# A change to a kernel

A Trainium2 kernel in raw Bass. Each change is traced through the code before it is run; then its result is given, and at the end why.

## The inputs

From the reference program:

~~~python
D_MODEL = 1024
BATCH = 1
SEQ = 256
DEPTH = 2
DEC_BATCH = 8
DEC_SEQ = 1
PAST_LEN = 2048
PAGE_SIZE = 128
S5_WIDTH = D_MODEL // 2
S5_GROUP = 16
S5_GROUPS = S5_WIDTH // S5_GROUP
S5_STATE = 64
GDN_HEAD_DIM = 128
GDN_WIDTH = D_MODEL // 2
GDN_HEADS = GDN_WIDTH // GDN_HEAD_DIM
GDN_CONV = 4
GDN_CHUNK = 64
QKV_WIDTH = 3 * GDN_WIDTH
D_FF = (7 * D_MODEL) // 2
N_EXPERTS = 8
TOP_K = 2
N_DENSE = (DEPTH + 1) // 2
N_MOE = DEPTH // 2
N_MOD = 6
NORM_EPS = 1e-6
L2_EPS = 1e-6
IN_SIZES = (S5_WIDTH, QKV_WIDTH, GDN_WIDTH, GDN_HEADS, GDN_HEADS, D_MODEL, D_MODEL)
IN_COLS = S5_WIDTH + QKV_WIDTH + GDN_WIDTH + 2 * GDN_HEADS + 2 * D_MODEL
kernel_name = 'hybrid_s5_gdn_adaln_moe_step'
~~~

The reference program's inputs, by name, type and shape:

~~~text
x_prompt: float32 [1, 256, 1024]
x_sample: float32 [8, 1, 1024]
c_prompt: float32 [1, 1024]
c_sample: float32 [8, 1024]
state_s5_re: float32 [2, 8, 32, 64]
state_s5_im: float32 [2, 8, 32, 64]
state_gdn: float32 [2, 8, 4, 128, 128]
state_conv: float32 [2, 8, 3, 1536]
g_mix: float32 [2, 1024]
g_ffn: float32 [2, 1024]
g_final: float32 [1024]
w_ada: float32 [2, 1024, 6144]
b_ada: float32 [2, 6144]
w_in: float32 [2, 1024, 4616]
s5_lambda_re: float32 [2, 32, 64]
s5_lambda_im: float32 [2, 32, 64]
s5_log_dt: float32 [2, 32]
s5_b_re: float32 [2, 32, 64, 16]
s5_b_im: float32 [2, 32, 64, 16]
s5_c_re: float32 [2, 32, 16, 64]
s5_c_im: float32 [2, 32, 16, 64]
s5_d: float32 [2, 512]
w_s5_glu: float32 [2, 512, 2048]
gdn_conv_w: float32 [2, 4, 1536]
gdn_a_log: float32 [2, 4]
gdn_dt_bias: float32 [2, 4]
gdn_norm_w: float32 [2, 128]
w_gdn_out: float32 [2, 512, 1024]
w_out: float32 [2, 1024, 1024]
w_ffn_gate_up: float32 [1, 1024, 7168]
w_ffn_down: float32 [1, 3584, 1024]
w_router: float32 [1, 1024, 8]
b_router: float32 [1, 8]
w_exp_gate_up: float32 [1, 8, 1024, 7168]
w_exp_down: float32 [1, 8, 3584, 1024]
~~~

## The kernel

This version passes the check below. Parts that the changes do not touch are left out, as marked.

~~~python
import math
from contextlib import ExitStack
import numpy as np
import concourse.bass as bass
from concourse import mybir
ALU = mybir.AluOpType
ACT = mybir.ActivationFunctionType
AX = mybir.AxisListType
F32 = mybir.dt.float32
F32R = mybir.dt.float32r
I32 = mybir.dt.int32
P = 128
D = 1024
SEQ = 256
NB = 8
N = SEQ + NB
KD = D // P
DEPTH = 2
S5W = D // 2
G5, C5, ST = 32, 16, 64
UT = S5W // P
JT = G5 * ST // P
HD = 128
NH = 4
QT = 3 * NH
# ... lines 26 to 28 left out
FF = 7 * D // 2
FT = FF // P
NE = 8
CAP = 96
PASSES = -(-N // CAP)
EPS = 1e-6
SLOT = 8
RING = 7
SPL = 4
ADA_T = 6 * D // P
ADA_S = KD * 2
# ... lines 40 to 52 left out
UP_S, DOWN_S = 2 * FT * KD // SLOT, FT * KD // SLOT
FFN_S = UP_S + DOWN_S
MIX0_END = ADA_S * (2 + len(ADA_IN[0])) + MIX_S
# ... lines 56 to 66 stand in the diff
               ("lam_re", JT), ("lam_im", JT), ("log_dt", JT), ("a_log", NH), ("dt_bias", NH), ("g_final", KD),
               ("b_router", NE), ("quad", 4)):
    COLS[_n] = (_at, _w)
    _at += _w
NCOL = _at
MASKS = ["ident", "upper", "strict", "blk", "blkT", "lev0", "lev1", "lev2"]
BASE = 16
def trunk_program(nc, x_in, c_in, cols_in, masks_in, iota_in, sel_in, bpk_in, cpk_in, bt_in, s5s_in, gdn_in, conv_in,
                  wab_in, wr_in, w_in, y_out, s5_out, gdnp_out, gdns_out, conv_out):
    with ExitStack() as ctx:
        def sb(name, shape, dt=F32):
            return ctx.enter_context(nc.sbuf_tensor(name, shape, dt))
        sems = {}
        def sem(name):
            if name not in sems:
                sems[name] = ctx.enter_context(nc.semaphore(name))
            return sems[name]
        xT = sb("xT", [P, KD, N])
        hT = sb("hT", [P, KD, N])
        slab = sb("slab", [P, QT * (3 + N) + QT * N])
        raw = slab[:, 0:QT * (3 + N)].rearrange("p (a b) -> p a b", b=3 + N)
        cv = slab[:, QT * (3 + N):].rearrange("p (a b) -> p a b", b=N)
        arena = sb("arena", [P, 2 * FT * N])
        ring = sb("ring", [P, RING, SLOT * P])
        bpk = sb("bpk", [P, UT, 2, P])
# ... lines 92 to 94 left out
        cols = sb("cols", [P, DEPTH, NCOL])
        masks = sb("masks", [P, len(MASKS), P])
        selw = sb("selw", [P, NE, NE])
        ones = sb("ones", [P, P])
# ... lines 99 to 104 left out
        wab = sb("wab", [P, DEPTH, KD, 2 * NH])
        wr = sb("wr", [P, KD, NE])
        s5o = sb("s5o", [P, JT, 2, 1 + NB])
        uh = sb("uh", [P, UT, N], F32R)
        cvo = sb("cvo", [P, QT, 1 + NB, 3])
# ... lines 110 to 116 left out
        mu = sx[:, 3, :]
# ... lines 118 to 128 left out
        ywt = sb("ywt", [P, 1])
        bank = [ctx.enter_context(nc.psum_tensor(f"bank{b}", [P, 512], F32)) for b in range(8)]
        where = lambda t: nc.lookup_mls(t).memorylocations[0].addr
        arena_at, slab_at = where(arena), where(slab)
        def over(name, shape, base, at, dt=F32R):
            return nc.alloc_sbuf_tensor_at(name, shape, dt, offset=base + 4 * at)
# ... lines 135 to 137 left out
        ident, upper, strict, blk, blkT = (masks[:, i, :] for i in range(5))
        def ar(at, *shape):
            n = int(np.prod(shape))
            v = arena[:, at:at + n]
            if len(shape) == 2:
                return v.rearrange("p (a b) -> p a b", b=shape[1])
            if len(shape) == 3:
                return v.rearrange("p (a b c) -> p a b c", b=shape[1], c=shape[2])
            return v
        B1 = 1024
# ... lines 148 to 164 left out
        s_pr = ar(1 * B1, NH, P)
        s0 = ar(5 * B1, NH * NB, P)
# ... lines 167 to 182 left out
        usplit = [(over(f"uhi{i}", [P, SLOT * P], a, b), over(f"ulo{i}", [P, SLOT * P], c, e))
                  for i, (a, b, c, e) in enumerate(upairs)]
        hth, htl = over("hth", [P, 3, D], slab_at, 0), over("htl", [P, 3, D], where(bpk), 0)
# ... lines 186 to 202 stand in the diff
        full = [sem(f"full{b}") for b in range(8)]
# ... lines 204 to 241 left out
        def mm(pe, out, rhs, start, stop):
            first = stream.blk == 0
# ... lines 244 to 255 left out
        def takes(eng, ins, name):
# ... lines 257 to 281 stand in the diff
                body(e, e, e // 2, e, e % 2, None)
            body.finish(NE)
            eng.wait_ge(sem("cnt_done"), 1)
            most = eng.value_load(cnt[0:1, 0:1])
            with eng.If(most > CAP):
                with eng.Fori(1, PASSES) as a:
                    body.begin(a * (NE + 1), a * (NP + 1), a)
                    with eng.Fori(0, NP) as i:
                        for s in range(2):
                            body(a * NE + i * 2 + s, a * (NE + 1) + i * 2 + s, a * (NP + 1) + i, i * 2 + s, s, a)
# ... lines 292 to 301 stand in the diff
        def place_sem(m):
            p = m % ERING
            return landed[(MIX1_END + p) % RING] if p < RING else landed2[p - RING]
        def place_count(q, m):
            p = m % ERING
            before = len([n for n in range(MIX1_END) if n % RING == (MIX1_END + p) % RING]) if p < RING else 0
            return q * (16 * FFN_S // ERING) + 16 * (before + m // ERING + 1)
# ... lines 309 to 330 left out
        def _(pe):
# ... lines 332 to 349 left out
            def project(name, rhs, kt, readers=1):
                ps = open_bank(pe, name, readers)
# ... lines 352 to 364 stand in the diff
                for slot in range(2):
# ... lines 366 to 405 left out
            def ada_slots(n):
                for _ in range(n):
# ... lines 408 to 410 left out
                    first = True
# ... lines 412 to 432 left out
            def mixer(l):
                if l == 0:
# ... lines 435 to 438 left out
                    pe.wait_ge(ld["masks"], 16)
# ... lines 440 to 443 left out
                def h_tile(k):
                    pe.wait_ge(sem("h_act"), KD * l + k + 1)
                    return hT[:, k, :]
                project(("in", l, 0), h_tile, KD)
# ... lines 448 to 454 stand in the diff
                for m in range(UT):
                    taken(pe, ("in", l, m))
                pe.wait_ge(sem("mu_done"), l + 1)
                ps = open_bank(pe, ("bus", l))
# ... lines 459 to 466 stand in the diff
                    if j % 4 == 1:
# ... lines 468 to 598 left out
            def token_sums(name, squares, n):
                ps = open_bank(pe, name)
# ... lines 601 to 608 stand in the diff
                    return lambda h: cv[:, h, P * c:P * c + P]
                def k(c):
                    return lambda h: cv[:, NH + h, P * c:P * c + P]
# ... lines 612 to 707 left out
            def gdn_samples(l, fill):
# ... lines 709 to 718 left out
                for h in range(NH):
# ... lines 720 to 722 left out
                    if h % 2 == 0:
# ... lines 724 to 731 stand in the diff
                ps = open_bank(pe, name)
                close(pe.matmul(ps[:, 0:hb], ones[:, :], sx[:, 0, 0:hb], start=True, stop=True), name)
# ... lines 734 to 767 left out
            def dense():
# ... lines 769 to 775 left out
                            pe.wait_ge(sem("act_done"), it * (BODY // 2) + f if f >= 2 else it * (BODY // 2 - 1 + f) + 1)
# ... lines 777 to 786 left out
                        pe.wait_ge(sem("down_taken"), m - 1)
# ... lines 788 to 797 left out
                pe.wait_ge(sem("down_taken"), KD)
                stream.pos += FFN_S
            def experts_setup():
                pe.wait_ge(ld["route"], 32)
                pe.wait_ge(sem("h_smp"), 4)
                ps = [open_bank(pe, ("rl", g)) for g in range(3)]
                for k in range(KD):
# ... lines 805 to 812 stand in the diff
# ... lines 813 to 831 left out
            class Experts:
# ... lines 833 to 857 stand in the diff
                        self.gather(i, pg)
# ... lines 859 to 866 stand in the diff
                                pe.wait_ge(sem("ye_done"), g * 2 + m // 4 + 1)
# ... lines 868 to 881 left out
# ... lines 882 to 941 stand in the diff
# ... lines 942 to 950 left out
        def _(sp):
# ... lines 952 to 965 left out
            def mixer_slot(l, n0, n1):
                def wait(n):
                    if n == n1 - 1:
                        filled(sp, ("wo", l, KD - 1))
                    else:
                        sp.wait_ge(used, (MIX0_END - 1) * l + n - n0 + 1)
                return wait
            first = ADA_S + RING
            for n in range(first):
                if n >= RING:
                    sp.wait_ge(used, n - RING + 1)
                sp.dma_start(ring[:, n % RING, :], w_in[n]).then_inc(landed[n % RING], 16)
# ... lines 978 to 984 stand in the diff
            sp.dma_start(wr[:, :, :], wr_in).then_inc(ld["route"], 16)
            segment(first, MIX0_END, lambda n: sp.wait_ge(used, n + 1), "slots_used", first)
            segment(MIX0_END, FFN0_END, mixer_slot(0, 0, MIX0_END), "lo_done", 0)
            segment(FFN0_END, MIX1_END, lambda n: sp.wait_ge(sem("lo_done"), n - MIX0_END + 1), "slots_used", MIX0_END - 1)
            m1 = mixer_slot(1, FFN0_END, MIX1_END)
            for n in range(MIX1_END, MIX1_END + RING):
                m1(n - RING)
                sp.dma_start(ring[:, n % RING, :], w_in[n]).then_inc(landed[n % RING], 16)
            def expert_weights(q, e, s0, s1):
                for s in range(s0, s1):
                    if not (s0 and s < ERING):
                        sp.wait_ge(sem("e_used"), q * FFN_S + (s - ERING + 1))
# ... lines 997 to 1011 left out
        def _(act):
# ... lines 1013 to 1021 left out
            def squares(done=None, n=0):
# ... lines 1023 to 1244 left out
                act.wait_ge(sem("act_done"), it * (BODY // 2) + (f + 1))
                act.activation(sg[:, f % 2, :], bank[2 * (f % 2)][:, 0:N], ACT.Silu).then_inc(sem("silu_done"), 1)
                act.wait_ge(sem("act_done"), it * (BODY // 2) + (f + 2))
# ... lines 1248 to 1271 left out
            for g in range(3):
                m = P if g < 2 else NB
                for half in range(2):
                    name = ("ht", g, half)
                    ps = filled(act, name)
                    gives(act.activation(hth[0:m, g, 512 * half:512 * half + 512], ps[0:m, :], ACT.Copy), name)
            act.wait_ge(sem("sel_done"), 1)
            act.activation(rtx[:, 6:9, :], rtx[:, 6:9, :], ACT.Exp).then_inc(sem("rexp_done"), 1)
# ... lines 1280 to 1316 stand in the diff
            root_next()
            squares("x_ffn", KD)
            root(5)
        @block.vector
        def _(v):
# ... lines 1322 to 1433 left out
            def gain_parts():
                W = [P, JT, 32]
# ... lines 1436 to 1453 left out
            def turned_by(o, x, yn, l, done):
                W = [P, JT, 32]
# ... lines 1456 to 1464 left out
            def s5_table_top(l):
                v.wait_ge(sem("tab_half"), l + 1)
                n = HALF // 2
                W = [P, JT, n]
# ... lines 1469 to 1485 left out
            def s5_direct(l):
                name = ("k0", l)
                ps = filled(v, name)[:, 0:UT * 32].rearrange("p (u s) -> p u s", u=UT)
                W = [P, UT, 4, 32]
# ... lines 1490 to 1498 left out
            def s5_samples(l):
# ... lines 1500 to 1506 stand in the diff
                A = [bc(c_(i).rearrange("p (u a) -> p u a", a=4)[:, :, :, None], W) for i in (12, 13, 16, 17)]
# ... lines 1508 to 1522 left out
                tt(si, b, e, ALU.add)
# ... lines 1524 to 1530 stand in the diff
# ... lines 1531 to 1562 left out
            def conv_samples(l):
                W = [P, QT, NB]
                wv = lambda t: bc(col(l, "conv_w", QT * t, QT)[:, :, None], W)
# ... lines 1566 to 1572 stand in the diff
                    tt(e, src, wv(t), ALU.mult)
# ... lines 1574 to 1580 stand in the diff
# ... lines 1581 to 1625 left out
            def samples_in(l):
# ... lines 1627 to 1630 left out
                W = [NB, NH, NB]
# ... lines 1632 to 1904 left out
            def route():
# ... lines 1906 to 1913 left out
                W = [P, 3, NE, NE]
# ... lines 1915 to 1952 left out
            class Experts:
# ... lines 1954 to 1961 left out
                def choose(self, e, a):
                    for t in range(3):
                        m = P if t < 2 else NB
                        for s in range(2):
                            p1 = pick[0:m, 0, t, bass.ds(e + s, 1)]
# ... lines 1967 to 1995 stand in the diff
                    xs, e, gate = self.samples()
                    v.tensor_tensor(e, acc[:, :, SEQ:N], gate, ALU.mult).then_inc(sem("x_spill"), 1)
                    v.wait_ge(sem("x_spill"), a * (KD + 2) - (KD + 1))
                    v.tensor_tensor(xs, xs, e, ALU.add).then_inc(sem("x_spill"), 1)
                    for k in range(KD):
                        self.onto(k, acc[:, k, 0:SEQ]).then_inc(sem("x_spill"), 1)
# ... lines 2002 to 2008 left out
                def early(self, k):
                    if k == 0:
                        v.wait_ge(sem("down_taken"), (NE + 1) * KD)
                        xs, e, gate = self.samples()
                        d(v.tensor_tensor(e, acc[:, :, SEQ:N], gate, ALU.mult))
# ... lines 2014 to 2020 stand in the diff
                    d(v.tensor_tensor(xs, xs, e, ALU.add))
                    for k in range(KD):
                        v.wait_ge(sem("down_full"), g * KD + (KD + k + 1))
                        self.onto(k, bank[LAST[k]][:, 0:SEQ]).then_inc(sem("x_ffn"), 1)
                    v.wait_ge(sem("x_ffn"), 2 * KD)
                    v.tensor_copy(ini[:, 3:4], e[:, 0, 0:1]).then_inc(sem("down_taken"), KD)
                def spilled(self):
                    pass
                def __call__(self, q, g, pg, e, sub, a):
# ... lines 2030 to 2047 stand in the diff
                        self.weigh(e + 1, a)
                        if sub:
                            self.choose(e + 1, a)
            v.memset(ones[:, :], 1.0).then_inc(sem("ones_done"), 1)
            v.wait_ge(ld["masks"], 16)
            mixer(0)
            def low(m, count):
                v.wait_ge(sem("hi_done"), count)
                v.tensor_tensor(wlo[:, m % SPL, :], ring[:, (low.base + m) % RING, :], whi[:, m % SPL, :].bitcast(F32),
                                ALU.subtract).then_inc(sem("lo_done"), 1)
# ... lines 2058 to 2070 left out
            v.tensor_copy(ini[:, 2:3], rstd[:, 0:1]).then_inc(sem("act_done"), 1)
# ... lines 2072 to 2078 left out
                v.wait_ge(sem("silu_done"), it * (BODY // 2) + (f + 1))
                v.tensor_tensor(sg[:, f % 2, :], sg[:, f % 2, :], bank[2 * (f % 2) + 1][:, 0:N],
                                ALU.mult).then_inc(sem("act_done"), 1)
# ... lines 2082 to 2093 left out
                return bank[4 + m % 2], lambda ins: ins.then_inc(sem("down_taken"), 1)
# ... lines 2095 to 2128 left out
        def _(pool):
            def p(ins):
                then(pool, ins, "p")
            def tables(l):
# ... lines 2133 to 2146 left out
                while n < HALF // 2:
                    W = [P, JT, n]
# ... lines 2149 to 2160 left out
            def layer(l):
# ... lines 2162 to 2166 left out
                for b in range(JT // 2):
# ... lines 2168 to 2174 left out
                    p(pool.tensor_tensor(s4, prot, s4, ALU.subtract))
# ... lines 2176 to 2184 stand in the diff
                pool.tensor_tensor(lg[:, :, :], hT[:, :, :], mg[:, :, :].bitcast(F32), ALU.subtract).then_inc(sem("low_in"), 1)
                for i in range(GATE_S):
# ... lines 2187 to 2191 left out
                    hi, lo = usplit[i % len(usplit)]
# ... lines 2193 to 2199 stand in the diff
                    if h == 2:
                        pool.wait_ge(sem("svn_done"), l + 1)
                    part, eg = s0[:, NB * h:NB * h + NB, :], rowb[:, 0, NB * h:NB * h + NB, None]
# ... lines 2203 to 2207 left out
                pool.dma_start(gdns_out[l], s0).then_inc(sem("gs_out"), 16)
# ... lines 2209 to 2221 left out
            p(pool.memset(dcT[:, :].bitcast(F32), 0.0))
            p(pool.memset(yh[:, :].bitcast(F32), 0.0))
# ... lines 2224 to 2231 stand in the diff
def _slots(blocks):
    n = blocks.shape[0]
    return blocks.reshape(n // SLOT, SLOT, P, P).transpose(0, 2, 1, 3).reshape(n // SLOT, P, SLOT * P)
def _flat(tiles):
    return tiles.reshape(-1, P, P)
def _pairs(w):
    b = _blocks(w)
    h = b.shape[0] // 2
    return _flat(np.stack([b[:h], b[h:]], axis=1))
# ... lines 2241 to 2243 left out
def _const():
# ... lines 2245 to 2252 left out
    masks = np.stack([m[n] for n in MASKS], axis=1).astype(np.float32)
    iota = np.broadcast_to(np.arange(PASSES * CAP, dtype=np.float32), (P, PASSES * CAP)).copy()
    sel = np.broadcast_to((np.arange(NE)[None, :] < np.arange(NE)[:, None]).astype(np.float32), (P, NE, NE)).copy()
    return masks, iota, sel
def layouts(i):
    L = range(DEPTH)
    x = np.concatenate([i["x_prompt"][0], i["x_sample"][:, 0]], axis=0)
    c = np.concatenate([i["c_prompt"], i["c_sample"]], axis=0)
    masks, iota, sel = _const()
    feat = lambda v: v.reshape(-1, P).T
    row = lambda v: np.broadcast_to(v[None, :], (P, v.shape[0]))
    cols = []
    for l in L:
        dt = np.repeat(i["s5_log_dt"][l], ST)
        parts = dict(g_mix=feat(i["g_mix"][l]), g_ffn=feat(i["g_ffn"][l]), b_ada=feat(i["b_ada"][l]),
# ... lines 2268 to 2272 left out
        cols.append(np.concatenate([parts[n] for n in COLS], axis=1))
    cols = np.stack(cols, axis=1)
    bpk = np.zeros((DEPTH, UT, 4, 2, C5, 2, 2, ST), np.float32)
# ... lines 2276 to 2284 left out
    bpk = bpk.reshape(DEPTH, UT, P, 2, P).transpose(0, 2, 1, 3, 4)
# ... lines 2286 to 2290 left out
    wab = np.stack([i["w_in"][l][:, ab:ab + 2 * NH].reshape(KD, P, 2 * NH).transpose(1, 0, 2) for l in L], axis=1)
    wr = i["w_router"][0].reshape(KD, P, NE).transpose(1, 0, 2)
# ... lines 2293 to 2295 left out
    parts = [ada(0, 0)]
    for l in L:
# ... lines 2298 to 2305 left out
        fills, late, at = np.concatenate([w[UT + S5_STEPS:], glu], axis=0), ada(*ADA_LATE[l]), 0
# ... lines 2307 to 2311 left out
        parts += [_slots(_flat(_blocks(i["w_gdn_out"][l]))), _slots(_flat(_blocks(i["w_out"][l])))]
# ... lines 2313 to 2319 stand in the diff
                conv=conv, wab=wab, wr=wr, w=w)
OUTS = {"y": (P, KD, N), "s5": (DEPTH, P, JT, 2, 1 + NB), "gdnp": (DEPTH, P, NH, P), "gdns": (DEPTH, P, NH * NB, P),
        "convo": (DEPTH, P, QT, 1 + NB, 3)}
def kernel(**inputs):
# ... lines 2324 to 2331 left out
    for name, shape in OUTS.items():
# ... lines 2333 to 2339 left out
    cv = r["out_convo"].transpose(0, 3, 4, 2, 1).reshape(DEPTH, 1 + NB, 3, QT * P)
# ... lines 2341 to 2343 left out
~~~

## The check

Each version is built for the chip and then run in the instruction-level simulator with its race detector on. The run must end, and the outputs must be finite and agree with the reference within bounds. A version can fail by a data race, a semaphore race, a deadlock, NaN or inf, wrong values, a read of memory that it has not written, or a refusal by the build. The simulator fills memory that was never written with NaN and refuses most reads of bytes that still belong to an earlier tile. The race detector takes semaphore waits and drains, with what follows from them, as order. Queue order serves between TensorE's matmuls and transposes, except in the row-tile case below; on another engine it does not order a compute instruction's write after an earlier compute instruction's read, whatever the distance. It also counts as data races, when nothing orders them, two engines on one PSUM bank and 32-partition quadrant, reads included; two matmuls from different row tiles of one tiling mode into one bank and quadrant; and two Pool instructions in which different Q7 cores both read or both write the same 16 partitions, the cores being counted from each operand's start partition. A wait on an engine's compute instruction covers its earlier compute instructions. Most reads of SBUF or PSUM bytes last written under another tensor's name are refused, padding included.

## Change 1, to the kernel above

~~~diff
--- before.py
+++ after.py
@@ -56,11 +56,10 @@
 FFN0_END = MIX0_END + FFN_S
 MIX1_END = FFN0_END + ADA_S * (1 + len(ADA_IN[1])) + MIX_S
 CH = 512
-BAT = 4
-NCH = FT // BAT
-ERING = 12
-CT = P // 32
-YP = 2
+NCH = FT // 4
+ERING = 14
+TT = CAP // 32
+DQ = D // 4
 COLS = {}
 _at = 0
 for _n, _w in (("g_mix", KD), ("g_ffn", KD), ("b_ada", ADA_T), ("s5_d", UT), ("conv_w", TAPS * QT), ("gdn_w", 1),
@@ -186,17 +185,18 @@
         acc = cv[:, 0:KD, :]
         PAIR = 2 * CAP
         gx = over("gx", [P, KD, PAIR], where(hT), 0, F32)
-        ea = ar(2 * B1, FT, CAP)
-        at_e = 2 * B1 + FT * CAP
-        srow = ar(at_e, 2, BAT, CAP)
-        ys = ar(at_e + 2 * BAT * CAP, KD, CAP)
+        ea = ar(2 * B1, NCH, TT * P)
+        at_e = 2 * B1 + NCH * TT * P
+        erow = ar(at_e, 2, TT, P)
+        srow = ar(at_e + 2 * TT * P, 2, TT, P)
+        ys = ar(at_e + 4 * TT * P, D)
         ring2 = over("ring2", [P, ERING - RING, SLOT * P], where(whi), 0, F32)
-        yh = over("yh", [P, D], arena_at, at_e + 4 * CH)
+        yh = over("yh", [P, D], arena_at, at_e + 5 * CH)
         yl = over("yl", [P, D], slab_at, QT * (3 + N) + KD * N + 4)
-        dcT = over("dcT", [P, N], arena_at, at_e + 4 * CH + D)
-        dsel = over("dsel", [P, 3, PAIR], arena_at, at_e + 4 * CH + D + N)
-        dw = ar(at_e + 4 * CH + D + N + 3 * PAIR, 3, CAP)
-        iota = ar(at_e + 4 * CH + D + N + 3 * PAIR + 3 * CAP, PASSES * CAP)
+        dcT = over("dcT", [P, N], arena_at, at_e + 5 * CH + D)
+        dsel = over("dsel", [P, 3, PAIR], arena_at, at_e + 5 * CH + D + N)
+        dw = ar(at_e + 5 * CH + D + N + 3 * PAIR, 3, CAP)
+        iota = ar(at_e + 5 * CH + D + N + 3 * PAIR + 3 * CAP, PASSES * CAP)
         def col(l, name, i=0, w=None):
             at, width = COLS[name]
             return cols[:, l, at + i:at + i + (width - i if w is None else w)]
@@ -257,25 +257,29 @@
             gives(ins, name)
             b, _, n = group[name]
             eng.wait_ge(free[b], n)
-        LOADS = ("x", "c", "cols", "masks", "iota", "route", "states", "wab")
+        LOADS = ("x", "c", "cols", "masks", "iota", "route", "states")
         for b in range(8):
             sem(f"full{b}")
         ld = {n: sem(f"in_{n}") for n in LOADS}
         block = ctx.enter_context(nc.Block())
         WARM = {("ffn", 0): 11, ("mix", 1): 7, ("ffn", 1): 12}
         LAG = SPL - 1
-        BACK = 1
-        ROWS = 3
-        COMBINE = range(4, 12)
-        DCT = 12
+        TURN = 3
+        ROWS = 0
+        COMBINE = range(4, 8)
+        DCT = 9
         LAST = (0, 1, 2, 3, 5, 6, 7, 0)
         EARLY = range(24, 24 + 4 * KD, 4)
         GATHER = range(UP_S + 6, UP_S + 14, 2)
         NP = NE // 2
         def both(b):
             return b[:, 0:2 * PAIR].rearrange("p (a b) -> p a b", b=PAIR)
-        def four(b):
-            return b[:, 0:BAT * CAP].rearrange("p (a b) -> p a b", b=CAP)
+        def up_bank(c, r):
+            return bank[TT * (c % 2) + r]
+        def down_bank(r):
+            return bank[TT + r]
+        def quarter(j, r):
+            return (j, r) if j < TT else (r, TT)
         def rounds_of(eng, body):
             body.begin(0, 0, None)
             for e in range(NE):
@@ -292,10 +296,10 @@
                     body.end(a * (NE + 1) + NE, a)
                 body.spilled()
         ADAS = [(0, 0)] + ADA_IN[0] + [ADA_LATE[0]] + ADA_IN[1] + [ADA_LATE[1]]
-        def batch_after(m):
-            return [c for c in range(NCH) if m == 2 * BAT * (c + 1)]
-        def half_down_after(m):
-            return [p for p in range(KD // YP) if m == UP_S + FT * YP // SLOT * (p + 1)]
+        def chunk_after(m):
+            return [c for c in range(NCH) if m == KD * (c + 1)]
+        def turned_after(m):
+            return [c for c in range(NCH) if m == KD * (c + 1) + TURN + 1]
         def place(m):
             p = m % ERING
             return ring[:, (MIX1_END + p) % RING, :] if p < RING else ring2[:, p - RING, :]
@@ -352,13 +356,18 @@
                 for k in range(kt):
                     ins = mm(pe, ps[:, 0:N], rhs(k), k == 0, k == kt - 1)
                 close(ins, name)
+            def narrow(out, w, x, start, stop):
+                m = w.shape[1]
+                for a in range(0, m, 32):
+                    b = min(a + 32, m)
+                    ins = pe.matmul(out[a:b, :], w[:, a:b], x, start=start, stop=stop)
+                return ins
             def tok_logits(name, w):
                 ps = open_bank(pe, name)
                 for g in range(3):
                     m = P if g < 2 else NB
                     for k in range(KD):
-                        ins = pe.matmul(ps[0:m, 8 * g:8 * g + 8], hT[:, k, P * g:P * g + m], w[:, k, :],
-                                        start=k == 0, stop=k == KD - 1)
+                        ins = narrow(ps[0:m, 8 * g:8 * g + 8], hT[:, k, P * g:P * g + m], w[:, k, :], k == 0, k == KD - 1)
                 close(ins, name)
             def bu(l, i):
                 ps = [open_bank(pe, ("bu", l, 2 * i + h)) for h in range(2)]
@@ -448,7 +457,7 @@
                 for m in range(1, UT):
                     project(("in", l, m), lambda k: hT[:, k, :], KD)
                 if l == 0:
-                    pe.wait_ge(ld["wab"], 16)
+                    pe.wait_ge(ld["states"], 48)
                 tok_logits(("ab", l), wab[:, l])
                 powers(l)
                 pe.wait_ge(sem("b_in"), 16 * (l + 1))
@@ -459,8 +468,7 @@
                 for i in range(UT):
                     for c in range(2):
                         o = 32 * (2 * i + c)
-                        ins = pe.matmul(ps[:, o:o + 32], bpk[:, i, c, :], mu[:, 32 * i:32 * i + 32],
-                                        start=True, stop=True)
+                        ins = narrow(ps[:, o:o + 32], bpk[:, i, c, :], mu[:, 32 * i:32 * i + 32], True, True)
                 close(ins, ("bus", l))
                 ends = ada_ends(l)
                 for j in range(1, S5_STEPS, 2):
@@ -601,8 +609,7 @@
                 for g in range(3):
                     m = P if g < 2 else NB
                     for i in range(n):
-                        ins = pe.matmul(ps[0:m, n * g + i:n * g + i + 1], squares[:, i, P * g:P * g + m], ones[:, 0:1],
-                                        start=True, stop=True)
+                        ins = narrow(ps[0:m, n * g + i:n * g + i + 1], squares[:, i, P * g:P * g + m], ones[:, 0:1], True, True)
                 close(ins, name)
             def gdn(l, fill):
                 def q(c):
@@ -724,8 +731,7 @@
                         ps = open_bank(pe, name)
                     for b in range(NB):
                         i = h % 2 * NB + b
-                        ins = pe.matmul(ps[:, 2 * i:2 * i + 2], s0[:, h * NB + b, :], cv[:, h:h + NH + 1:NH, SEQ + b],
-                                        start=True, stop=True)
+                        ins = narrow(ps[:, 2 * i:2 * i + 2], s0[:, h * NB + b, :], cv[:, h:h + NH + 1:NH, SEQ + b], True, True)
                     if h % 2:
                         close(ins, name)
                 name = ("sqk", l)
@@ -805,8 +811,7 @@
                     pe.wait_ge(sem("h_act"), 2 * KD + k + 1)
                     for g in range(3):
                         m = P if g < 2 else NB
-                        ins = pe.matmul(ps[g][0:m, 0:NE], hT[:, k, P * g:P * g + m], wr[:, k, :],
-                                        start=k == 0, stop=k == KD - 1)
+                        ins = narrow(ps[g][0:m, 0:NE], hT[:, k, P * g:P * g + m], wr[:, k, :], k == 0, k == KD - 1)
                         if k == KD - 1:
                             close(ins, ("rl", g))
                 for g in range(3):
@@ -833,25 +838,21 @@
                 def gather(self, i, pg):
                     if i == 0:
                         pe.wait_ge(sem("dsel_done"), pg * 1 + 1)
+                    if i >= 2:
+                        pe.wait_ge(sem("gx_done"), pg * 4 + (i - 1))
                     for m in (2 * i, 2 * i + 1):
                         for t in range(3):
                             for src in (hth, htl):
-                                ins = pe.matmul(bank[i][:, PAIR * (m % 2):PAIR * (m % 2) + PAIR],
+                                ins = pe.matmul(bank[6 + i % 2][:, PAIR * (m % 2):PAIR * (m % 2) + PAIR],
                                                 src[:, t, m * P:(m + 1) * P], dsel[:, t, :], start=t == 0 and src is hth,
                                                 stop=t == 2 and src is htl)
                     ins.then_inc(sem("gather_full"), 1)
-                def turn(self, q, p):
-                    pe.wait_ge(sem("e_ys"), q * (KD // YP) + p + 1)
-                    for m in range(YP * p, YP * p + YP):
-                        ins = pe.transpose(bank[4 + m // 4][0:CAP, P * (m % 4):P * (m % 4) + P], ys[:, m, :], ident)
-                    if YP * (p + 1) % 4 == 0:
-                        ins.then_inc(sem("ye_full"), 1)
                 def combine(self, m, g):
                     if m == 0:
                         pe.wait_ge(sem("ye_done"), g * 2 + 2)
                     pe.wait_ge(sem("down_taken"), g * KD + (KD + m - 1))
-                    pe.matmul(bank[4 + m % 2][:, 0:N], yh[:, m * P:(m + 1) * P], dcT[:, :], start=True, stop=False)
-                    pe.matmul(bank[4 + m % 2][:, 0:N], yl[:, m * P:(m + 1) * P], dcT[:, :],
+                    pe.matmul(bank[6 + m % 2][:, 0:N], yh[:, m * P:(m + 1) * P], dcT[:, :], start=True, stop=False)
+                    pe.matmul(bank[6 + m % 2][:, 0:N], yl[:, m * P:(m + 1) * P], dcT[:, :],
                               start=False, stop=True).then_inc(sem("down_full"), 1)
                 def begin(self, g, pg, a):
                     for i in range(4):
@@ -859,8 +860,8 @@
                 def end(self, g, a):
                     for m in range(KD):
                         self.combine(m, g)
+                    pe.wait_ge(sem("down_taken"), g * KD + 2 * KD)
                 def finish(self, g):
-                    self.turn(NE - 1, KD // YP - 1)
                     for t, (n0, n1) in enumerate(((SEQ, N), (0, SEQ))):
                         for m in range(KD):
                             if t == 0 and m % 4 == 0:
@@ -882,60 +883,58 @@
                 def __call__(self, q, g, pg, e, sub, a):
                     expert(self, q, g, pg, sub, a)
             def expert(self, q, g, pg, sub, a):
-                def emptied(c):
-                    if a is not None or q or c >= 2:
-                        pe.wait_ge(sem("act_done"), q * NCH + (FT + 1 + max(c - 1, 0)))
-                def product(out, w, b, x, first, last):
-                    for j in range(CT):
-                        ins = pe.matmul(out[32 * j:32 * j + 32, :], w[:, b * P + 32 * j:b * P + 32 * j + 32], x,
-                                        start=first, stop=last)
-                    return ins
-                if sub == 0:
-                    pe.wait_ge(sem("gx_done"), pg * 4 + 4)
-                mine = slice(CAP * sub, CAP * sub + CAP)
+                def slot_products(s, x, first, last):
+                    w = place(s)
+                    for r in range(TT):
+                        for j in range(4):
+                            t, c = quarter(j, r)
+                            o = up_bank(s // KD, r) if s < UP_S else down_bank(r)
+                            ins = pe.matmul(o[32 * j:32 * j + 32, 0:DQ], x(t), w[:, DQ * c:DQ * c + DQ],
+                                            start=first, stop=last)
+                    ins.then_inc(sem("e_used"), 1)
+                def turn(c):
+                    pe.wait_ge(sem("act_done"), q * NCH + (FT + 1 + c + 1))
+                    if c:
+                        pe.wait_ge(sem("turned_done"), q * NCH + c)
+                    for r in range(TT):
+                        ins = pe.transpose(bank[6][:, P * r:P * r + P], erow[:, c % 2, r, :], ident)
+                    ins.then_inc(sem("turned_full"), 1)
+                mine = CAP * sub
                 for s in range(UP_S):
-                    f, half = s // 2, s % 2
-                    c = f // BAT
+                    c, k = s // KD, s % KD
                     pe.wait_ge(place_sem(s), place_count(q, s))
-                    if s % (2 * BAT) == 0:
-                        emptied(c)
-                    o = bank[2 * (c % 2) + half][:, CAP * (f % BAT):CAP * (f % BAT) + CAP]
-                    for k in range(KD):
-                        ins = product(o, place(s), k, gx[:, k, mine], k == 0, k == KD - 1)
-                    ins.then_inc(sem("e_used"), 1)
-                    if a is None and s == BACK and not (q == 0):
-                        self.turn(q - 1, KD // YP - 1)
+                    if sub == 0 and c == 0 and k % 2 == 0:
+                        pe.wait_ge(sem("gx_done"), pg * 4 + (k // 2 + 1))
+                    if c == 1 and k == 0:
+                        pe.wait_ge(sem("e_ys"), g * 2 + 2)
+                    if c >= 2 and k == 0:
+                        pe.wait_ge(sem("act_done"), q * NCH + (FT + 1 + c - 1))
+                    slot_products(s, lambda t: gx[:, k, mine + 32 * t:mine + 32 * t + 32], k == 0, k == KD - 1)
+                    if k == TURN and c:
+                        turn(c - 1)
                     if s in COMBINE:
-                        self.combine(s - COMBINE[0], g)
+                        for m in (2 * (s - COMBINE[0]), 2 * (s - COMBINE[0]) + 1):
+                            self.combine(m, g)
                     if s == DCT:
                         pe.wait_ge(sem("dw_done"), g * 3 + 3)
-                        pe.wait_ge(sem("down_taken"), g * KD + 2 * KD - 1)
+                        pe.wait_ge(sem("down_taken"), g * KD + 2 * KD)
                         for t in range(3):
                             m = P if t < 2 else NB
-                            ins = pe.transpose(bank[4][0:CAP, P * t:P * t + m], dw[0:m, t, :], ident[0:m, 0:m])
+                            ins = pe.transpose(bank[7][0:CAP, P * t:P * t + m], dw[0:m, t, :], ident[0:m, 0:m])
                         ins.then_inc(sem("dcT_full"), 1)
-                for m in range(KD):
-                    if m % YP == 0 and (a is not None or q or m > YP):
-                        pe.wait_ge(sem("e_ys"), q * (KD // YP) + (m // YP - 1))
-                    for k in range(FT):
-                        b = m * FT + k
-                        s, i = UP_S + b // SLOT, b % SLOT
-                        if i == 0:
-                            pe.wait_ge(place_sem(s), place_count(q, s))
-                        if m == 0 and k % BAT == 0:
-                            pe.wait_ge(sem("act_done"), q * NCH + (FT + 1 + k // BAT + 1))
-                        ins = product(bank[6 + m // YP % 2][:, CAP * (m % YP):CAP * (m % YP) + CAP], place(s), i, ea[:, k, :],
-                                      k == 0, k == FT - 1)
-                        if i == SLOT - 1:
-                            ins.then_inc(sem("e_used"), 1)
-                            for p in half_down_after(s - BACK):
-                                if p == 0:
-                                    pe.wait_ge(sem("dcT_done"), q * 1 + 1)
-                                self.turn(q, p)
-                            if sub and s in GATHER:
-                                self.gather(GATHER.index(s), pg + 1)
-                if a is not None:
-                    self.turn(q, KD // YP - 1)
+                for f in range(FT):
+                    s, c, i = UP_S + f, f // 4, f % 4
+                    pe.wait_ge(place_sem(s), place_count(q, s))
+                    if f == 0:
+                        pe.wait_ge(sem("dcT_done"), q * 1 + 1)
+                    if i == 0:
+                        pe.wait_ge(sem("turned_done"), q * NCH + (c + 1))
+                    at = lambda t: P * i + 32 * t if i < TT else P * t + CAP
+                    slot_products(s, lambda t: ea[:, c, at(t):at(t) + 32], f == 0, f == FT - 1)
+                    if f == TURN:
+                        turn(NCH - 1)
+                    if sub and s in GATHER:
+                        self.gather(GATHER.index(s), pg + 1)
             mixer(0)
             rms(("ffn", 0))
             dense()
@@ -978,7 +977,7 @@
             sp.dma_start(cpk[:, :, :, :], cpk_in[0]).then_inc(sem("c5_in"), 16)
             sp.dma_start(bt[:, :, :, :], bt_in[0]).then_inc(sem("bt_in"), 16)
             sp.dma_start(bpk[:, :, :, :], bpk_in[0]).then_inc(sem("b_in"), 16)
-            sp.dma_start(wab[:, :, :, :], wab_in).then_inc(ld["wab"], 16)
+            sp.dma_start(wab[:, :, :, :], wab_in).then_inc(ld["states"], 16)
             sp.dma_start(s5s[:, :, :, :, :], s5s_in).then_inc(ld["states"], 16)
             sp.dma_start(conv0[:, :, :, :, :], conv_in).then_inc(ld["states"], 16)
             sp.dma_start(selw[:, :, :], sel_in).then_inc(ld["route"], 16)
@@ -1280,37 +1279,43 @@
             class Experts:
                 def gathered(self, i, pg):
                     act.wait_ge(sem("gather_full"), pg * 4 + (i + 1))
-                    act.activation(gx[:, 2 * i:2 * i + 2, :], both(bank[i]), ACT.Copy).then_inc(sem("gx_done"), 1)
-                def rows(self, g):
+                    act.activation(gx[:, 2 * i:2 * i + 2, :], both(bank[6 + i % 2]), ACT.Copy).then_inc(sem("gx_done"), 1)
+                def rows(self, g, q, a):
                     act.wait_ge(sem("ywt_done"), g + 1)
+                    if a is not None or q:
+                        act.wait_ge(sem("e_used"), q * FFN_S)
+                        act.wait_ge(sem("ye_done"), g * 2)
+                    for r in range(TT):
+                        ins = act.activation(ys[0:CAP, DQ * r:DQ * r + DQ], down_bank(r)[0:CAP, 0:DQ], ACT.Copy)
+                    ins.then_inc(sem("e_ys"), 1)
+                    act.wait_ge(sem("e_ys"), g * 2 + 2)
                     for half in range(2):
-                        act.wait_ge(sem("ye_full"), g * 2 + (half + 1))
-                        act.activation(yh[0:CAP, 512 * half:512 * half + 512], bank[4 + half][0:CAP, :], ACT.Copy,
+                        act.activation(yh[0:CAP, 512 * half:512 * half + 512], ys[0:CAP, 512 * half:512 * half + 512], ACT.Copy,
                                        scale=ywt[0:CAP, 0:1]).then_inc(sem("yh_done"), 1)
                 def begin(self, g, pg, a):
                     for i in range(4):
                         self.gathered(i, pg)
                 def end(self, g, a):
-                    self.rows(g)
+                    self.rows(g, a * NE + NE, a)
                 def finish(self, g):
-                    self.rows(g)
+                    self.rows(g, NE, None)
                 def spilled(self):
                     act.wait_ge(sem("x_spill"), (KD + 2) * (PASSES - 1))
                 def __call__(self, q, g, pg, e, sub, a):
                     expert(self, q, g, pg, e, sub, a)
             def expert(self, q, g, pg, e, sub, a):
                 for m in range(FFN_S + 1):
-                    for c in batch_after(m):
+                    if m == ROWS:
+                        self.rows(g, q, a)
+                    for c in chunk_after(m):
                         act.wait_ge(sem("e_used"), q * FFN_S + m)
-                        if not (a is None and q == 0 and c < 2):
-                            act.wait_ge(sem("act_done"), q * NCH + (FT + 1 + c - 1))
-                        act.activation(srow[:, c % 2, :, :], four(bank[2 * (c % 2)]), ACT.Silu).then_inc(sem("silu_done"), 1)
-                    for p in half_down_after(m):
-                        act.wait_ge(sem("e_used"), q * FFN_S + m)
-                        act.activation(ys[:, YP * p:YP * p + YP, :],
-                                       bank[6 + p % 2][:, 0:YP * CAP].rearrange("p (a b) -> p a b", b=CAP), ACT.Copy).then_inc(sem("e_ys"), 1)
-                    if m == ROWS:
-                        self.rows(g)
+                        act.wait_ge(sem("act_done"), q * NCH + (FT + c))
+                        for r in range(TT):
+                            ins = act.activation(srow[:, c % 2, r, :], up_bank(c, r)[:, 0:P], ACT.Silu)
+                        ins.then_inc(sem("silu_done"), 1)
+                    for c in turned_after(m):
+                        act.wait_ge(sem("turned_full"), q * NCH + (c + 1))
+                        act.activation(ea[:, c, :], bank[6][:, 0:TT * P], ACT.Copy).then_inc(sem("turned_done"), 1)
                     if sub and m - 1 in GATHER:
                         self.gathered(GATHER.index(m - 1), pg + 1)
             rounds_of(act, Experts())
@@ -1500,7 +1505,7 @@
                 name = ("bus", l)
                 ps = filled(v, name)[:, 0:2 * JT * NB].rearrange("p (u c a b) -> p u c a b", c=2, a=4, b=NB)
                 if l == 0:
-                    v.wait_ge(ld["states"], 32)
+                    v.wait_ge(ld["states"], 48)
                 W = [P, UT, 4, NB]
                 quads = lambda t: t.rearrange("p (u a) b -> p u a b", a=4)
                 a, b, e = (sx[:, i, :].rearrange("p (u a b) -> p u a b", a=4, b=NB) for i in range(3))
@@ -1524,7 +1529,7 @@
                 v.tensor_copy(sr, a).then_inc(sem("s_smp"), 1)
                 v.wait_ge(sem("s_smp"), l + 1)
                 if l:
-                    v.wait_ge(sem("s5_out"), 16)
+                    v.wait_ge(sem("parts_out"), 48)
                 d(v.tensor_copy(s5o[:, :, :, 1:1 + NB], s5s[:, l]))
             def s5_pair(l, b):
                 name = ("bu", l, b)
@@ -1566,7 +1571,7 @@
                 o = cv[:, :, SEQ:N]
                 e = sx[:, 0, 0:QT * NB].rearrange("p (i b) -> p i b", b=NB)
                 if l == 0:
-                    v.wait_ge(ld["states"], 32)
+                    v.wait_ge(ld["states"], 48)
                 tt(o, conv0[:, l, :, :, 0], wv(0), ALU.mult)
                 for t in range(1, TAPS):
                     src = conv0[:, l, :, :, t] if t < 3 else raw[:, :, 3 + SEQ:3 + N]
@@ -1574,7 +1579,7 @@
                     if t < 3:
                         tt(o, o, e, ALU.add)
                 if l:
-                    v.wait_ge(sem("cv_out"), 16)
+                    v.wait_ge(sem("parts_out"), 48)
                 d(v.tensor_copy(cvo[:, :, 0, :], raw[:, :, SEQ:SEQ + 3]))
                 d(v.tensor_copy(cvo[:, :, 1:1 + NB, 0:2], conv0[:, l, :, :, 1:3]))
                 v.tensor_copy(cvo[:, :, 1:1 + NB, 2], raw[:, :, 3 + SEQ:3 + N]).then_inc(sem("cvo_done"), 1)
@@ -1967,29 +1972,38 @@
                             ins = v.tensor_scalar(dsel[0:m, t, CAP * s:CAP * s + CAP], self.columns(m, a), p1, None,
                                                   ALU.is_equal)
                     ins.then_inc(sem("dsel_done"), 1)
-                def rows(self, g):
+                def rows(self, g, q, a):
+                    v.wait_ge(sem("ywt_done"), g + 1)
+                    if a is not None or q:
+                        v.wait_ge(sem("e_used"), q * FFN_S)
+                    for r in range(TT):
+                        ins = v.tensor_copy(ys[32 * r:32 * r + 32, TT * DQ:D], down_bank(r)[CAP:P, 0:DQ])
+                    ins.then_inc(sem("e_ys"), 1)
+                def low(self, g):
                     for half in range(2):
                         i = slice(512 * half, 512 * half + 512)
                         v.wait_ge(sem("yh_done"), g * 2 + (half + 1))
-                        v.scalar_tensor_tensor(yl[0:CAP, i], bank[4 + half][0:CAP, :], ywt[0:CAP, 0:1], yh[0:CAP, i].bitcast(F32),
+                        v.scalar_tensor_tensor(yl[0:CAP, i], ys[0:CAP, i], ywt[0:CAP, 0:1], yh[0:CAP, i].bitcast(F32),
                                                ALU.mult, ALU.subtract).then_inc(sem("ye_done"), 1)
                 def add(self, m, g):
                     v.wait_ge(sem("down_full"), g * KD + (KD + m + 1))
-                    v.tensor_tensor(acc[:, m, :], acc[:, m, :], bank[4 + m % 2][:, 0:N],
+                    v.tensor_tensor(acc[:, m, :], acc[:, m, :], bank[6 + m % 2][:, 0:N],
                                     ALU.add).then_inc(sem("down_taken"), 1)
                 def begin(self, g, pg, a):
                     if a is not None:
                         v.memset(acc, 0.0).then_inc(sem("acc_zero"), 1)
                         v.wait_ge(sem("acc_zero"), a)
                     self.choose(0, a)
-                    v.memset(ywt[:, :], 0.0).then_inc(sem("ywt_done"), 1)
-                    for half in range(2):
-                        v.memset(bank[4 + half][0:CAP, :], 0.0).then_inc(sem("ye_full"), 1)
+                    v.memset(ywt[:, :], 0.0)
+                    for r in range(TT):
+                        ins = v.memset(down_bank(r)[:, 0:DQ], 0.0)
+                    ins.then_inc(sem("ywt_done"), 1)
                     if a is None:
                         route_weights()
                     self.weigh(0, a)
                 def end(self, g, a):
-                    self.rows(g)
+                    self.rows(g, a * NE + NE, a)
+                    self.low(g)
                     for m in range(KD):
                         self.add(m, g)
                     v.wait_ge(sem("down_taken"), g * KD + 2 * KD)
@@ -2014,7 +2028,8 @@
                         d(v.tensor_tensor(xs, xs, e, ALU.add))
                     d(self.onto(k, acc[:, k, 0:SEQ]))
                 def finish(self, g):
-                    self.rows(g)
+                    self.rows(g, NE, None)
+                    self.low(g)
                     xs, e, gate = self.samples()
                     v.wait_ge(sem("smp_full"), 1)
                     d(v.tensor_tensor(e, bank[4][:, 0:KD * NB].rearrange("p (k b) -> p k b", b=NB), gate, ALU.mult))
@@ -2030,18 +2045,21 @@
                     expert(self, q, g, pg, e, sub, a)
             def expert(self, q, g, pg, e, sub, a):
                 for m in range(FFN_S):
-                    for c in batch_after(m):
+                    if m == ROWS:
+                        self.rows(g, q, a)
+                        self.low(g)
+                    for c in chunk_after(m):
                         v.wait_ge(sem("silu_done"), q * NCH + (FT + c + 1))
-                        v.tensor_tensor(ea[:, BAT * c:BAT * c + BAT, :], srow[:, c % 2, :, :], four(bank[2 * (c % 2) + 1]),
-                                        ALU.mult).then_inc(sem("act_done"), 1)
-                    if m == ROWS + 1:
-                        self.rows(g)
+                        for r in range(TT):
+                            ins = v.tensor_tensor(erow[:, c % 2, r, :], srow[:, c % 2, r, :], up_bank(c, r)[:, P:2 * P], ALU.mult)
+                        ins.then_inc(sem("act_done"), 1)
                     if m == DCT + 1:
                         v.wait_ge(sem("dcT_full"), q * 1 + 1)
-                        v.tensor_reduce(ywt[0:CAP, 0:1], bank[4][0:CAP, 0:N], AX.X, ALU.max).then_inc(sem("ywt_done"), 1)
-                        v.tensor_scalar(dcT[0:CAP, :], bank[4][0:CAP, 0:N], 0.0, None, ALU.is_gt).then_inc(sem("dcT_done"), 1)
+                        v.tensor_reduce(ywt[0:CAP, 0:1], bank[7][0:CAP, 0:N], AX.X, ALU.max).then_inc(sem("ywt_done"), 1)
+                        v.tensor_scalar(dcT[0:CAP, :], bank[7][0:CAP, 0:N], 0.0, None, ALU.is_gt).then_inc(sem("dcT_done"), 1)
                     if m - 1 in COMBINE:
-                        self.add(m - 1 - COMBINE[0], g)
+                        for k in (2 * (m - 1 - COMBINE[0]), 2 * (m - 1 - COMBINE[0]) + 1):
+                            self.add(k, g)
                     if a is None and e == NE - 1 and m in EARLY:
                         self.early(EARLY.index(m))
                     if m == UP_S:
@@ -2176,9 +2194,9 @@
                     pool.tensor_copy(pw[:, 5:7, j0:j0 + 3:2].rearrange("p c j -> p j c"),
                                      s4[:, :, :, HALF - 1]).then_inc(sem("s_back"), 1)
                 pool.wait_ge(sem("cvo_done"), l + 1)
-                pool.dma_start(conv_out[l], cvo[:, :, :, :]).then_inc(sem("cv_out"), 16)
+                pool.dma_start(conv_out[l], cvo[:, :, :, :]).then_inc(sem("parts_out"), 16)
                 pool.wait_ge(sem("s5o_done"), l + 1)
-                pool.dma_start(s5_out[l], s5o[:, :, :, :]).then_inc(sem("s5_out"), 16)
+                pool.dma_start(s5_out[l], s5o[:, :, :, :]).then_inc(sem("parts_out"), 16)
                 filled(pool, ("in", l, UT + S5_STEPS + WHOLE - 1))
                 pool.wait_ge(sem("e_done"), NC * (l + 1))
                 pool.wait_ge(sem("high_in"), 2 * l + 1)
@@ -2193,7 +2211,7 @@
                     pool.tensor_tensor(lo[:, :], ring[:, unit_at(l, WHOLE + i) % RING, :], hi[:, :].bitcast(F32),
                                        ALU.subtract).then_inc(sem("vlo_done"), 1)
                 pool.wait_ge(sem("sp_done"), l + 1)
-                pool.dma_start(gdnp_out[l], s_pr).then_inc(sem("sp_out"), 16)
+                pool.dma_start(gdnp_out[l], s_pr).then_inc(sem("parts_out"), 16)
                 taken(pool, ("sgb", l))
                 for h in range(NH):
                     filled(pool, ("skq", l, h // 2))
@@ -2224,8 +2242,7 @@
             p(pool.memset(yl[:, :].bitcast(F32), 0.0))
             p(pool.memset(dsel[:, 2, :].bitcast(F32), 0.0))
             pool.memset(acc, 0.0).then_inc(sem("pad_done"), 1)
-            for n in ("cv_out", "s5_out", "sp_out"):
-                pool.wait_ge(sem(n), 32)
+            pool.wait_ge(sem("parts_out"), 96)
 def _blocks(w):
     K, M = w.shape
     return w.reshape(K // P, P, M // P, P).transpose(2, 0, 1, 3)
@@ -2313,7 +2330,8 @@
         if l == 0:
             parts += [_slots(_pairs(i["w_ffn_gate_up"][0])), _slots(_flat(_blocks(i["w_ffn_down"][0])))]
     for e in range(NE):
-        parts += [_slots(_pairs(i["w_exp_gate_up"][0, e])), _slots(_flat(_blocks(i["w_exp_down"][0, e])))]
+        parts += [i["w_exp_gate_up"][0, e].reshape(KD, P, 2, NCH, 4, P).transpose(3, 0, 1, 4, 2, 5).reshape(UP_S, P, D),
+                  i["w_exp_down"][0, e].reshape(DOWN_S, P, D)]
     w = np.concatenate(parts, axis=0)
     c = np.concatenate([_fm(c), np.zeros((P, KD, 32 - c.shape[0]), np.float32)], axis=2)
     return dict(x=_fm(x), c=c, cols=cols, masks=masks, iota=iota, sel=sel, bpk=bpk, cpk=cpk, bt=bt, s5s=s5, gdn=gdn,
~~~

### Trace

1. Hunks in order.
- Constants: ERING 12 to 14, TT=3, DQ=256, NCH=28//4=7.
- Buffers: `ea`, `erow`, `srow`, `ys`, and moved `yh`, `dcT`, `dsel`, `dw`, `iota`.
- LOADS loses "wab"; "states" waits become 48.
- TURN=3, ROWS=0, COMBINE 4..7, DCT=9. `up_bank` uses banks 0-5, `down_bank` 3-5.
- `narrow` splits small matmuls into 32-column pieces at five sites.
- PE Experts: gather into banks 6 and 7, combine into 6 and 7, `turn` into bank 6, DCT transpose into bank 7; tokens are now stationary.
- ACT: `rows`, Silu per chunk, copy of bank 6 into `ea` with `turned_done`.
- Vector: `rows`, `low`, erow product, memset of banks 3-5.
- Pool: `parts_out` replaces three semaphores.
- Host layout of the expert weights.

2. Space and shapes. `ea` takes 7*384=2688 floats from 2048, so at_e=4736. `erow` and `srow` take 768 each and `ys` 1024, which is 2560=5*CH, where `yh` starts. The rest is 1024+264+576+288+288, ending at 9736 of 14784. `ring2` is 28 KiB from `whi`; the declarations of `whi` and its neighbour are left out, as is the length of `landed2`. 84/14=6 is whole, so `place_count` stays exact.

3. `narrow`: is the start flag safe when several 32-column tiles share a bank? `out[a:b, :]` lies in its own quadrant, and the Trainium skill's page "PSUM — Partial Sum Buffer" gives the zero region as bank times quadrants written. In `tok_logits` each g finishes its k loop before the next g opens. The last piece's increment covers the earlier ones, since matmuls complete in order. Sound.

4. Merged semaphores. Three SP loads give "states" 48, and every printed wait asks for 48. For `parts_out`, layer 0 gives 48. Could layer 1 meet a wait of 48 early? Its first DMA waits `cvo_done` 2, and Vector reaches that only past `wait_ge(sem("parts_out"), 48)`. The final 96 is the full sum. Whether an unprinted line names `sp_out` cannot be seen.

5. Arithmetic of the products. For j<3, `quarter` gives (t=j, c=r); for j=3 it gives (r, 3). Bank r thus holds tokens 0-95 of column quarter r, with token tile r of quarter 3 in partitions 96-127. The host transpose gives (chunk, k, P, block, gate/up, 128), so 256 columns are one block's gate then up. After the transpose, block i<3 sits at P*i+32t and block 3 at P*t+96, as `at` says. The down product lands likewise; ACT copies `[0:CAP]` to column quarter r and Vector copies `[CAP:P]` to rows 32r, columns 768 on. ACT and Vector share a bank there but in different quadrants. The values come out right.

6. Banks 0-5 across chunks. The `act_done` base is FT+1. At c=2 PE waits FT+2, so chunk 0 is consumed; at c=6 it waits FT+6, so chunk 4 is. Down starts in banks 3-5, last used by chunk 5: turn(5) at chunk 6, k=3 waits FT+7, so chunk 5 is consumed. Chunk 1 of the next expert waits `e_ys` g*2+2, which both readers of the down banks raise. Ordered.

7. `srow[0]` at the next expert's c=0: the last reader is chunk 6, because NCH is odd. ACT waits `act_done` q*7+FT, one short of chunk 6. However, ACT also waits `e_used` q*84+8, and PE passed turn(6), which waited the full count, before that increment. The question closes through PE. `erow` is covered the same way by `e_used`.

8. `ys` reuse: ACT waits `ye_done` g*2. Vector's overwrite follows its own `add` waits on `down_full`, which PE raises after `ye_done`. Ordered. The first trip reads banks memset by Vector under `ywt_done` 1.

9. Banks 6 and 7 in chunk 0. combine(1) writes bank 7 at s=4, while the explicit wait for gather 3's evacuation comes only at k=6. combine(0) waited `ye_done` g*2+2; Vector raised that after `yh_done`, which ACT raised after its `gathered(3)`. That closes it. DCT at s=9 waits `down_taken` g*KD+2*KD, so every combine bank is free; turn(0) at s=11 inherits that.

10. Bank 6 during down, sub=1, for example q=1. At f=3 (s=59) PE runs `turn(NCH - 1)`, whose transposes write `bank[6]` and raise `turned_full` to 7+7=14. ACT at m=KD*7+4=60 waits 14 and reads: `act.activation(ea[:, c, :], bank[6][:, 0:TT * P], ACT.Copy).then_inc(sem("turned_done"), 1)`. GATHER is range(62, 70, 2), so after f=6 PE runs gather(0), writing `bank[6 + i % 2]`, bank 6. Does anything hold that write until ACT has read?

11. Waits on PE between turn(6) and gather(0): f=4 waits `turned_done` q*NCH+2=9, where chunk 6's read raises it to 14. f=5 and f=6 wait only on weight landings, whose SP refills follow `e_used`, raised by PE itself. gather(0) waits `dsel_done` pg*1+1; its `if i >= 2` wait skips i=0. `dsel_done` comes from Vector's `choose` at m=UP_S, after chunk 6's product. In this loop Vector's link to ACT there is `silu_done` of chunk 6, which precedes ACT's chunk 6 copy because that copy needs Vector's `act_done` first. No path leads back from the copy. The wait for 14 comes only at f=24, eighteen slots later.

12. So the gather's write to bank 6 is unordered with ACT's read of the same bank and the same columns 0-383, in all quadrants. The skill's PSUM page says the hardware does not arbitrate a TensorE write against a ScalarE read. Elapsed time of three slots may keep them apart in execution, but it is no order.

13. Remaining places: gather(2) rewrites bank 6 after `gx_done` pg*4+1, the evacuation of gather(0), which is ordered. gather(1) in bank 7 follows the f=0 wait on `dcT_done`. Nothing else stands open in the printed lines.

14. Weighing: the arithmetic, the other banks and the merged counts hold. The missing order on bank 6 arises at the first sub=1 expert on every schedule. The forecast is a data race between PE's gather(0) and ACT's copy of the last turned chunk; unseen buffer declarations are the lesser doubt.

Verdict before the run: it fails with a data race (chance of passing: 8 in 100).

### Result

The version failed with a data race.

~~~text
PsumBankConflict: PSUM bank conflict (core 0): PE WRITE(bank6) and the earlier Activation READ(bank6) both use PSUM bank 6, partitions 0-31, and nothing orders them: the earlier instruction is Activation instruction #599 and engine PE is only synchronized with Activation instructions through #598.
Prior Instruction I-22738 : ACT Activation wait:S[turned_full]>=14 out=[dt.float32@arena_set+4352:[[14784, 128], [1, 384]]] in=[dt.float32@bank6_set:[[512, 128], [1, 384]], 0, 1, 0] func=ActivationFunctionType.Copy  update:S[turned_done]++1
Current Instruction I-8506 :  PE Matmult wait:S[dsel_done]>=2 out=[dt.float32@bank6_set:[[512, 128], [1, 192]]] in=[dt.float32r@dsel_87_set:[[576, 128], [1, 192]], dt.float32r@hth_80_set:[[3072, 128], [1, 128]]] start_tensor_calc=True stop_tensor_calc=False tile_size=(128, 128) tile_position=(0, 0) 
~~~

## Trying a fix

Steps 10 to 12 found this fault. The PE Matmult I-8506, waiting `dsel_done` >= 2, is `gather(0)` writing `bank6`; Activation I-22738, #599, waiting `turned_full` >= 14, reads it, and PE is synchronized only through #598. The repair must make PE wait for `turned_done` 14 before that gather.

~~~diff
--- before.py
+++ after.py
@@ -934,4 +934,6 @@
                     if f == TURN:
                         turn(NCH - 1)
+                    if sub and s == GATHER[0]:
+                        pe.wait_ge(sem("turned_done"), q * NCH + NCH)
                     if sub and s in GATHER:
                         self.gather(GATHER.index(s), pg + 1)
~~~

At s=62 PE now waits for all seven `turned_done` counts of its expert, so ACT's copy is ordered before `gather(0)`. The wait cannot close a cycle: PE raised `turned_full` at s=59, and ACT copies at m=60, before its own wait for `gather_full` at m=63. The next increment of `turned_done` needs a later PE transpose. The remaining risk is a hidden fault in the final combination, the spill passes or left-out buffer declarations. Chance of passing: 77 in 100.

The patched version passed the check.

The run confirms that the wait for `q * NCH + NCH` orders `gather(0)` after ACT's copy and that no second fault of the check's kinds lay behind it; the patched version was not run on a chip. The patch cures the fault. For `sub=1` experts the later wait on `turned_done` at `f=24` becomes redundant. No other printed place needs mending.

## Why change 1 failed

The rule comes from the check: two engines on one PSUM bank and 32-partition quadrant need an order, reads included. The original gathered into `bank[i]`, banks 0 to 3, and its first output row had waited for every `act_done` chunk before the gathers began. A chip has the same missing order; the Trainium skill's PSUM page says that colliding accesses raise `PSUM_COLLISION` and give wrong data. Whether the three slots hide it there was not run.

The trace in hindsight. Steps 10 to 12 decided it, and they hold: the pair of instructions matches the message, and the wait of 9 and the later wait at `f=24` match the code.

Step 9's chain also holds on the printed lines: `ye_done` follows `yh_done`, which follows `gathered(3)`, so `combine(1)` needs no wait of its own on `gx_done`. The patched version adds none and passed.

Steps 2 and 4 left open the neighbour of `whi`, the length of `landed2` and any unprinted use of `sp_out`. The patched version leaves those lines alone, so its pass answers them for the build and the simulator. The trace named no second fault, and the run showed none.

To carry over. When a change moves a matmul's output into a PSUM bank and 32-partition quadrant that another engine still evacuates, find what orders the first new write after that evacuation: a wait on its own semaphore at the count that it raises, or a chain that starts from it. A wait that follows an earlier instruction of the reading engine does not cover it.
